# A change to a kernel

A Trainium2 kernel in raw Bass. Each change is traced through the code before it is run; then its result is given, and at the end why.

## The inputs

From the reference program:

~~~python
D_MODEL = 1024
BATCH = 1
SEQ = 256
DEPTH = 2
N_MIXERS = 3
D_FF = 2816
RMS_EPS = 1e-6
S5_WIDTH = D_MODEL
S5_GROUP = 16
S5_GROUPS = S5_WIDTH // S5_GROUP
S5_STATE = 64
S5_CHUNK = 128
S5_DT_MIN = 1e-3
S5_DT_MAX = 1e-1
SB_HEAD_DIM = 64
SB_HEADS = D_MODEL // SB_HEAD_DIM
SB_BLOCK = 128
LRU_WIDTH = D_MODEL
LRU_BLOCK_WIDTH = 256
LRU_BLOCKS = LRU_WIDTH // LRU_BLOCK_WIDTH
LRU_CONV = 4
LRU_C = 8.0
N_S5 = len(range(0, DEPTH, N_MIXERS))
N_SB = len(range(1, DEPTH, N_MIXERS))
N_LRU = len(range(2, DEPTH, N_MIXERS))
kernel_name = "hybrid_s5_stickbreak_rglru_macaron"
~~~

The reference program's inputs, by name, type and shape:

~~~text
x: float32 [1, 256, 1024]
ffn1_norm: float32 [2, 1024]
ffn1_w_in: float32 [2, 1024, 5632]
ffn1_w_out: float32 [2, 2816, 1024]
mix_norm: float32 [2, 1024]
ffn2_norm: float32 [2, 1024]
ffn2_w_in: float32 [2, 1024, 5632]
ffn2_w_out: float32 [2, 2816, 1024]
final_norm: float32 [1024]
s5_w_in: float32 [1, 1024, 1024]
s5_lam_re: float32 [1, 64, 64]
s5_lam_im: float32 [1, 64, 64]
s5_log_dt: float32 [1, 64]
s5_b_re: float32 [1, 64, 64, 16]
s5_b_im: float32 [1, 64, 64, 16]
s5_c_re: float32 [1, 64, 16, 64]
s5_c_im: float32 [1, 64, 16, 64]
s5_d: float32 [1, 1024]
s5_w_out: float32 [1, 1024, 2048]
sb_w_qkv: float32 [1, 1024, 3072]
sb_w_out: float32 [1, 1024, 1024]
lru_w_in: float32 [0, 1024, 2048]
lru_conv_w: float32 [0, 4, 1024]
lru_conv_b: float32 [0, 1024]
lru_w_a: float32 [0, 4, 256, 256]
lru_b_a: float32 [0, 4, 256]
lru_w_x: float32 [0, 4, 256, 256]
lru_b_x: float32 [0, 4, 256]
lru_lambda: float32 [0, 1024]
lru_w_out: float32 [0, 1024, 1024]
~~~

## The kernel

This version passes the check below. Parts that the changes do not touch are left out, as marked.

~~~python
import math
from contextlib import ExitStack
import concourse.bass as bass
from concourse import mybir
F32, F32R, BF16, I32 = mybir.dt.float32, mybir.dt.float32r, mybir.dt.bfloat16, mybir.dt.int32
ALU = mybir.AluOpType
ACT = mybir.ActivationFunctionType
P = 128
SEQ = 256
D = 1024
DF = 2816
KB = D // P
NF = DF // P
EPS = 1e-6
RAW = 3
RING = 4
FFN_UNITS = 3 * NF
S5_IN, S5_OUT = KB, 2 * KB
FFN_BASE = [0, FFN_UNITS + S5_IN + S5_OUT]
S5_BASE = FFN_UNITS
FFN_BASE += [FFN_BASE[1] + FFN_UNITS]
ATT_BASE = FFN_BASE[2] + FFN_UNITS
FFN_BASE += [ATT_BASE + 4 * KB]
UNITS = FFN_BASE[3] + FFN_UNITS
BODY = 4
TURNS = (NF - 2) // BODY
assert (NF - 2) % BODY == 0 and (3 * BODY) % RAW == 0 and (3 * BODY) % RING == 0
GROUP, STATE = 16, 64
PAIRS = 32
CH = 2 * GROUP
STEPS = 4
CHUNKS = SEQ // STEPS
QUARTERS = 4
QP = PAIRS // QUARTERS
ROTATIONS = [(0, 1), (2, 3), (4, 5), (6, 7), (8, 9), (10, 11)]
assert 2 ** len(ROTATIONS) == CHUNKS
HEAD = 64
NEG = -1e30
TWO_PI = 2 * math.pi
# ... lines 40 to 42 left out
def gate_unit(base, f):
    return base + 3 * f - 1
def trunk(nc, x_in, gains, wstream, lam_re, lam_im, log_dt, b_re, b_im, c_re, c_im, skip, out):
    with ExitStack() as ctx:
        def sb(name, shape, dt=F32):
            return ctx.enter_context(nc.sbuf_tensor(name, shape, dt))
        def sem(name):
            return ctx.enter_context(nc.semaphore(name))
        raw = sb("raw", [P, RAW, D])
        w_hi = sb("w_hi", [P, RING, D], F32R)
        w_lo = sb("w_lo", [P, RING, D], F32R)
# ... lines 54 to 64 left out
        ident = sb("ident", [P, P])
# ... lines 66 to 68 left out
        with nc.sbuf_tensor("low_part", [P, 4096], F32) as low:
            pass
        m_hi = sb("m_hi", [P, KB, SEQ], F32R)
        m_lo = sb("m_lo", [P, KB, SEQ], F32R)
        with nc.sbuf_tensor("s5_memory", [P, 26 * 1024], F32) as arena:
            pass
# ... lines 75 to 81 left out
        c_raw = arena[:, 1024:2048].rearrange("p (r a h) -> p r a h", r=2, a=PAIRS)
        prep_tmp = [low[:, 2048 * k:2048 * k + 2048].rearrange("p (a j h) -> p a j h", a=PAIRS, j=STEPS)
                    for k in range(2)]
        powers = arena[:, 2048:2560].rearrange("p (w r a k) -> p w r a k", w=2, r=2, a=PAIRS)
# ... lines 86 to 111 left out
        acc = ctx.enter_context(nc.psum_tensor("acc", [P, 4, 512], F32))
        gu = ctx.enter_context(nc.psum_tensor("gu", [P, 2, 512], F32))
        mx = ctx.enter_context(nc.psum_tensor("mx", [P, 2, 512], F32))
        raw_in = [sem(f"raw_in{s}") for s in range(RAW)]
        hi_ready, lo_ready, unit_done = sem("hi_ready"), sem("lo_ready"), sem("unit_done")
        x_loaded = [sem(f"x_loaded{h}") for h in range(KB // 2)]
        first_half, half_hi, half_lo = sem("first_half"), sem("half_hi"), sem("half_lo")
        gain_loaded, s5_loaded = sem("gain_loaded"), sem("s5_loaded")
        x_ready, ghi_ready, g_ready = sem("x_ready"), sem("ghi_ready"), sem("g_ready")
        sq_ready, sq_added = sem("sq_ready"), sem("sq_added")
        sum_ready, rstd_ready = sem("sum_ready"), sem("rstd_ready")
        root_ready = sem("root_ready")
        acc_ready = sem("acc_ready")
        gu_scaled, silu_ready, h_ready = sem("gu_scaled"), sem("silu_ready"), sem("h_ready")
        hhi_ready, hlo_ready = sem("hhi_ready"), sem("hlo_ready")
        const_ready, eps_ready = sem("const_ready"), sem("eps_ready")
        par_ready, par_act, par_dve = sem("par_ready"), sem("par_act"), sem("par_dve")
        matrices_ready, turned, kernels_done = sem("matrices_ready"), sem("turned"), sem("kernels_done")
        prep_dve, prep_act = sem("prep_dve"), sem("prep_act")
        rot_ready = sem("rot_ready")
        u_scaled, turned_back = sem("u_scaled"), sem("turned_back")
        zeroed, own_done = sem("zeroed"), sem("own_done")
        u_ready, inflow_done, inflow_read = sem("u_ready"), sem("inflow_done"), sem("inflow_read")
        v_scanned, scan_read = sem("v_scanned"), sem("scan_read")
        real_ready, imag_ready = sem("real_ready"), sem("imag_ready")
        y_done, z_ready, z_turned = sem("y_done"), sem("z_ready"), sem("z_turned")
        m_hi_ready, m_ready = sem("m_hi_ready"), sem("m_ready")
        sg_ready, mix_read = sem("sg_ready"), sem("mix_read")
        rcol_done, rcol_ready, v_ready = sem("rcol_done"), sem("rcol_ready"), sem("v_ready")
        att_const, qk_ready, logits_done = sem("att_const"), sem("qk_ready"), sem("logits_done")
        az_ready, ez_ready, ln_ready = sem("az_ready"), sem("ez_ready"), sem("ln_ready")
        sp_ready, arg_done = sem("sp_ready"), sem("arg_done")
        wts_ready, o_done = sem("wts_ready"), sem("o_done")
        out_read = sem("out_read")
        dve_step, pool_step = sem("dve_step"), sem("pool_step")
        xg_ready, y_ready, stored = sem("xg_ready"), sem("y_ready"), sem("stored")
        def z_of(q):
            return u[:, QP * q:QP * (q + 1), :].rearrange("p a c -> p (a c)").rearrange(
                "p (j i h) -> p j i h", j=STEPS, i=4)
        def turned_z(q):
            return (gu, mx)[q // 2][:, q % 2, :].rearrange("p (j t c) -> p t c j", j=STEPS, t=2)
        def two_squares(p):
            return tmp[:, p % 2, 0:2, :].rearrange("p k t -> p (k t)")
        def diagonal(t):
            return bass.AP(t.tensor, t.offset, [list(t.ap[0]), [384, 2], [256, 2], [1, P]])
        scaled_u = ssq[:, :].rearrange("p (t n) -> p t n", t=2)
        def copy_u(copy, q, js):
            for j in js:
                for i in range(4):
                    src = scaled_u[CH * i:CH * (i + 1)].rearrange("p t (c j) -> p t c j", j=STEPS)[:, :, :, j]
                    last = copy(u[CH * j:CH * (j + 1), QP * q:QP * (q + 1), :].rearrange(
                        "p (t i) c -> p t i c", t=2)[:, :, i, :], src)
            return last
        def out_bank(cb):
            return (gu, mx)[cb // 2 % 2][:, cb % 2, 0:SEQ]
        def z_banks(cb):
            return acc[:, 2:4, 0:384] if cb % 2 else mx[:, :, 0:384]
        block = ctx.enter_context(nc.Block())
        def slot(ring, unit):
            return unit % ring
        @block.sync
        def _(sp):
            def load(unit, s, turn):
                if turn is not None:
                    sp.wait_ge(lo_ready, turn)
                sp.dma_start(raw[:, s, :], wstream[unit] if isinstance(unit, int)
                             else wstream[bass.ds(unit, 1)].rearrange("a p n -> (a p) n")).then_inc(raw_in[s], 16)
            def load_x(h):
                sp.dma_start(x[:, 2 * h:2 * h + 2, :], x_in[:, 2 * h:2 * h + 2, :]).then_inc(x_loaded[h], 16)
            sp.dma_start(raw[:, 0, 0:D // 2], wstream[0][:, 0:D // 2]).then_inc(first_half, 16)
            load_x(0)
            sp.dma_start(raw[:, 0, D // 2:D], wstream[0][:, D // 2:D]).then_inc(raw_in[0], 16)
            for h in range(1, KB // 2):
                load_x(h)
            load(1, 1, None)
            load(2, 2, None)
            for unit in range(RAW, 2 * RAW):
                load(unit, unit - RAW, unit - RAW + 1)
            for dst, src in ((par[:, 0, :], lam_re), (par[:, 1, :], lam_im),
                             (par[0:STATE, 2, :], log_dt[0:1, :].broadcast_to([STATE, PAIRS])),
# ... lines 192 to 206 left out
        def _(act):
            def split_hi(unit, s_raw, s_ring, known=None):
                act.wait_ge(raw_in[s_raw], 16 * (known if known is not None else unit // RAW + 1))
                if not isinstance(unit, int) or unit >= RING:
                    act.wait_ge(unit_done, unit - RING + 1)
                act.activation(w_hi[:, s_ring, :], raw[:, s_raw, :], ACT.Copy).then_inc(hi_ready, 1)
            def split_after(done):
                if done + RING < UNITS:
                    n = done + RING
                    split_hi(n, n % RAW, n % RING)
            def silu(n, f):
                act.wait_ge(gu_scaled, NF * n + f + 1)
                act.activation(tmp[:, f % 2, 2, :], tmp[:, f % 2, 0, :], ACT.Silu).then_inc(silu_ready, 1)
            def round_h(n, f):
                act.wait_ge(h_ready, NF * n + f + 1)
                act.activation(h_hi[:, f % 2, :], tmp[:, f % 2, 3, :], ACT.Copy).then_inc(hhi_ready, 1)
            def root(n):
                act.wait_ge(sum_ready, n + 1)
                if n == 0:
                    act.wait_ge(eps_ready, 1)
                else:
                    act.wait_ge(rstd_ready, n)
                act.activation(rstd[:, :], mx[:, 1, 0:SEQ], ACT.Sqrt, scale=1.0 / D,
                               bias=eps[:, :]).then_inc(root_ready, 1)
            def ffn_first(n, norm_index):
                root(norm_index)
                split_after(FFN_BASE[n])
                silu(n, 0)
                round_h(n, 0)
                split_after(FFN_BASE[n] + 1)
            def ffn_second(n):
                g = gate_unit(FFN_BASE[n], 1)
                split_after(g)
                silu(n, 1)
                round_h(n, 1)
                split_after(g + 1)
                split_after(g + 2)
            def ffn_turn(n, i):
                base = FFN_BASE[n]
                for m in range(BODY):
                    g0 = gate_unit(base, 2 + m)
                    f0 = NF * n + 2 + m
                    for k in range(3):
# ... lines 250 to 256 left out
                        n0 = g0 + k + RING
                        if isinstance(i, int) and n0 + 3 * BODY * i >= UNITS:
                            continue
                        act.wait_ge(raw_in[n0 % RAW], (16 * 3 * BODY // RAW) * i + 16 * (n0 // RAW + 1))
                        act.wait_ge(unit_done, 3 * BODY * i + (g0 + k + 1))
                        act.activation(w_hi[:, n0 % RING, :], raw[:, n0 % RAW, :],
                                       ACT.Copy).then_inc(hi_ready, 1)
            def ffn_loop(n, first, last):
                with act.Fori(first, last) as i:
                    ffn_turn(n, i)
            def scaled_block(n, d):
                if n == 0:
                    act.wait_ge(x_loaded[d // 2], 16)
                    act.wait_ge(gain_loaded, 16)
                else:
                    act.wait_ge(x_ready, KB * (n - 1) + d + 1)
                act.activation(g_hi[:, d, :], x[:, d, :], ACT.Copy,
                               scale=gain[:, n, d:d + 1]).then_inc(ghi_ready, 1)
            def squared_pair(n, p):
                two = x[:, 2 * p:2 * p + 2, :].rearrange("p k t -> p (k t)")
                if p == 0:
                    if n:
                        act.wait_ge(sum_ready, n)
                    dst = ssq[:, :]
                else:
                    if p == 3:
                        act.wait_ge(sq_added, 3 * n + 1)
                    dst = two_squares(p)
                act.activation(dst, two, ACT.Square).then_inc(sq_ready, 1)
            def norm_block(n, d):
                scaled_block(n, d)
                if d % 2:
                    squared_pair(n, d // 2)
            def norm(n):
                for d in range(KB):
                    norm_block(n, d)
            def s5_time_steps():
                pr = lambda k: par[:, k, :]
                act.wait_ge(s5_loaded, 16 * 9)
                act.activation(pr(3), pr(2), ACT.Exp).then_inc(par_act, 1)
            def s5_exponentials():
                pr = lambda k: par[:, k, :]
                act.wait_ge(par_ready, 2)
                act.activation(pr(6), pr(4), ACT.Exp).then_inc(par_act, 1)
                act.wait_ge(par_ready, 3)
                act.activation(pr(8), pr(7), ACT.Abs).then_inc(par_act, 1)
                act.activation(pr(9), pr(7), ACT.Sin).then_inc(par_act, 1)
                act.wait_ge(par_ready, 4)
                act.activation(pr(10), pr(8), ACT.Sin).then_inc(par_act, 1)
            def s5_prepare():
                for k in range(1, 16, 2):
                    act.wait_ge(turned, k + 1)
                    act.activation(state_in[k // 8][:, 4 * (k % 8):4 * (k % 8) + 4, :],
                                   mx[:, 1, :].rearrange("p (a s) -> p a s", a=4), ACT.Copy).then_inc(prep_act, 1)
            def s5_mixer():
                b = S5_BASE
                def inputs(q):
                    act.wait_ge(u_scaled, q + 1)
                    copy = lambda dst, src: act.activation(dst, src, ACT.Copy)
                    if q:
                        copy_u(copy, q, (0, 1)).then_inc(u_ready, 1)
                    copy_u(copy, q, (2, 3)).then_inc(u_ready, 1)
                split_after(b)
                split_after(b + 1)
                root(1)
                split_after(b + 2)
                inputs(0)
                split_after(b + 3)
                split_after(b + 4)
                split_after(b + 5)
                inputs(1)
                inputs(2)
                split_after(b + 6)
                inputs(3)
                split_after(b + 7)
                def gelu(q):
                    act.wait_ge(y_done, q + 1)
                    act.activation(z_of(q), acc[:, q, :].rearrange("p (i j h) -> p j i h", i=4, j=STEPS),
                                   ACT.Gelu_apprx_tanh).then_inc(z_ready, 1)
                def round_z(q):
                    act.wait_ge(z_turned, q + 1)
                    act.activation(m_hi[:, 2 * q:2 * q + 2, :].rearrange("p t (c j) -> p t c j", j=STEPS),
                                   turned_z(q), ACT.Copy).then_inc(m_hi_ready, 2)
                gelu(0)
                gelu(1)
                gelu(2)
                round_z(0)
                round_z(1)
                gelu(3)
                round_z(2)
                round_z(3)
                for cb in range(KB):
                    if cb:
                        norm_block(2, cb - 1)
                    split_after(b + KB + 2 * cb)
                    act.wait_ge(unit_done, b + KB + 2 * cb + 2)
                    act.activation(tmp[:, cb % 2, 2, :], gu[:, cb % 2, SEQ:2 * SEQ],
                                   ACT.Sigmoid).then_inc(sg_ready, 1)
                    split_after(b + KB + 2 * cb + 1)
                norm_block(2, KB - 1)
            def attention():
                b = ATT_BASE
                for k in range(3):
                    split_after(b + k)
                root(4)
                for k in range(3, KB):
                    split_after(b + k)
                q_ = b + KB
                def values(t, half):
                    act.activation(v[:, t, 512 * half:512 * half + 512], acc[:, 2 * t + half, :], ACT.Copy,
                                   scale=r_col[:, t:t + 1]).then_inc(v_ready, 1)
                def exponential(cb):
                    act.wait_ge(logits_done, cb + 1)
                    if cb >= 2:
                        act.wait_ge(sp_ready, cb - 1)
                    act.activation(az[:, cb % 2], z_banks(cb), ACT.Abs).then_inc(az_ready, 1)
                    act.wait_ge(az_ready, cb + 1)
                    act.activation(ez[:, :, :], az[:, cb % 2], ACT.Exp, scale=-1.0).then_inc(ez_ready, 1)
                def logarithm(cb):
                    act.wait_ge(ez_ready, cb + 1)
                    act.activation(az[:, cb % 2], ez[:, :, :], ACT.Ln, bias=1.0).then_inc(ln_ready, 1)
                def weights(cb):
                    act.wait_ge(arg_done, cb + 1)
                    if cb:
                        act.wait_ge(o_done, cb)
                    act.activation(wts[:, :, :], z_banks(cb), ACT.Exp).then_inc(wts_ready, 1)
                act.wait_ge(rcol_ready, 1)
                values(0, 0)
# ... lines 385 to 394 left out
                for cb in range(KB):
# ... lines 396 to 404 left out
                    act.wait_ge(o_done, cb + 1)
                    act.activation(m_hi[:, cb, :], acc[:, cb % 2, 0:SEQ], ACT.Copy).then_inc(m_hi_ready, 1)
                for cb in range(KB):
                    if cb:
# ... lines 409 to 411 left out
            def last_squares():
                for d in range(KB):
                    act.wait_ge(x_ready, 5 * KB + d + 1)
                    act.activation(squares_out[:, d, :], x[:, d, :], ACT.Square).then_inc(sq_ready, 1)
            act.dma_start(gain[:, :, :], gains).then_inc(gain_loaded, 16)
            half = slice(0, D // 2)
            act.wait_ge(first_half, 16)
            act.activation(w_hi[:, 0, half], raw[:, 0, half], ACT.Copy).then_inc(half_hi, 1)
            scaled_block(0, 0)
            scaled_block(0, 1)
            half = slice(D // 2, D)
            act.wait_ge(raw_in[0], 16)
            act.activation(w_hi[:, 0, half], raw[:, 0, half], ACT.Copy).then_inc(hi_ready, 1)
            for d in range(2, KB):
                scaled_block(0, d)
# ... lines 427 to 460 left out
        def _(dve):
            count = [0]
            def step(ins):
                count[0] += 1
                ins.then_inc(dve_step, 1)
                dve.wait_ge(dve_step, count[0])
            def split_lo(n):
                dve.wait_ge(hi_ready, n + 1)
                dve.tensor_tensor(w_lo[:, n % RING, :], raw[:, n % RAW, :], w_hi[:, n % RING, :].bitcast(F32),
                                  ALU.subtract).then_inc(lo_ready, 1)
            def split_after(done):
                if done + RING < UNITS:
                    split_lo(done + RING)
            def scale_gu(m, wait_units):
                dve.wait_ge(unit_done, wait_units)
                dve.tensor_tensor(tmp[:, m, 0:2, :], gu[:, m, :].rearrange("p (r t) -> p r t", r=2),
                                  rstd[:, :].unsqueeze(1).broadcast_to([P, 2, SEQ]), ALU.mult).then_inc(gu_scaled, 1)
            def hidden(m, n_f):
                dve.wait_ge(gu_scaled, n_f)
                dve.wait_ge(silu_ready, n_f)
                dve.tensor_tensor(tmp[:, m, 3, :], tmp[:, m, 2, :], tmp[:, m, 1, :], ALU.mult).then_inc(h_ready, 1)
                dve.wait_ge(h_ready, n_f)
                dve.wait_ge(hhi_ready, n_f)
                dve.tensor_tensor(h_lo[:, m, :], tmp[:, m, 3, :], h_hi[:, m, :].bitcast(F32),
                                  ALU.subtract).then_inc(hlo_ready, 1)
            def ffn_first(n, norm_index):
                root(norm_index)
                scale_gu(0, FFN_BASE[n] + 2)
                split_after(FFN_BASE[n])
                hidden(0, NF * n + 1)
                split_after(FFN_BASE[n] + 1)
            def ffn_second(n):
                g = gate_unit(FFN_BASE[n], 1)
                split_after(g)
                scale_gu(1, g + 2)
                hidden(1, NF * n + 2)
                split_after(g + 1)
            def ffn_turn(n, i):
                base = FFN_BASE[n]
                for m in range(BODY):
                    g0 = gate_unit(base, 2 + m)
                    f1 = BODY * i + (NF * n + 2 + m + 1)
                    for k in (-1, 0, 1):
# ... lines 504 to 510 left out
                        dve.tensor_tensor(w_lo[:, n0 % RING, :], raw[:, n0 % RAW, :],
                                          w_hi[:, n0 % RING, :].bitcast(F32),
                                          ALU.subtract).then_inc(lo_ready, 1)
            def ffn_loop(n, first, last):
                with dve.Fori(first, last) as i:
                    ffn_turn(n, i)
            def root(n):
                dve.wait_ge(root_ready, n + 1)
                dve.reciprocal(rstd[:, :], rstd[:, :]).then_inc(rstd_ready, 1)
                dve.wait_ge(rstd_ready, n + 1)
            def low_part(n, d):
                dve.wait_ge(ghi_ready, KB * n + d + 1)
                dve.scalar_tensor_tensor(g_lo[:, d, :], x[:, d, :], gain[:, n, d:d + 1], g_hi[:, d, :].bitcast(F32),
                                         ALU.mult, ALU.subtract).then_inc(g_ready, 1)
            def ffn_update(n, bank):
                if bank < 3:
                    dve.wait_ge(acc_ready, 3 * n + bank + 1)
                else:
                    dve.wait_ge(unit_done, FFN_BASE[n] + FFN_UNITS)
                two = x[:, 2 * bank:2 * bank + 2, :].rearrange("p k t -> p (k t)")
                dve.scalar_tensor_tensor(two, acc[:, bank, :], 0.5, two, ALU.mult, ALU.add).then_inc(x_ready, 2)
            def norm(n, layer):
                for bank in range(5):
                    if bank < 4:
                        ffn_update(layer, bank)
                    if bank:
                        dve.wait_ge(x_ready, KB * (n - 1) + 2 * bank)
                        low_part(n, 2 * bank - 2)
                        low_part(n, 2 * bank - 1)
            def s5_prepare():
                def copy_turned(k):
                    dve.wait_ge(turned, k + 1)
                    dve.tensor_copy(state_in[k // 8][:, 4 * (k % 8):4 * (k % 8) + 4, :],
                                    mx[:, 0, :].rearrange("p (a s) -> p a s", a=4)).then_inc(prep_dve, 1)
                for k in range(0, 8, 2):
                    copy_turned(k)
                dve.wait_ge(zeroed, 1)
                for k in range(8):
                    dve.wait_ge(kernels_done, k + 1)
                    src = mx[0:CH, k % 2, :].rearrange("p (a s) -> p a s", a=4)
                    for j in range(STEPS):
                        last = dve.tensor_copy(toep[CH * j:CH * (j + 1), 4 * k:4 * k + 4, CH * j:P],
                                               src[:, :, 0:P - CH * j])
                    last.then_inc(prep_dve, 1)
                for k in range(8, 16, 2):
                    copy_turned(k)
            def s5_scale_u(q):
                dve.wait_ge(unit_done, S5_BASE + 2 * q + 2)
                if q:
                    dve.wait_ge(u_ready, 2 * q)
                else:
                    dve.wait_ge(rot_ready, 1)
                dve.tensor_tensor(scaled_u, acc[:, q, :].rearrange("p (t n) -> p t n", t=2),
                                  rstd[:, :].unsqueeze(1).broadcast_to([P, 2, SEQ]), ALU.mult).then_inc(u_scaled, 1)
                if q == 0:
                    dve.wait_ge(u_scaled, 1)
                    copy_u(dve.tensor_copy, 0, (0, 1)).then_inc(u_ready, 1)
            def s5_scan(q):
                dve.wait_ge(inflow_done, q + 1)
                if q:
                    dve.wait_ge(scan_read, q)
                    dve.wait_ge(real_ready, q)
                else:
                    dve.wait_ge(hlo_ready, NF)
                re, im = ((gu, mx)[q % 2][:, r, :] for r in range(2))
                cos, sin = (rot[:, r, QP * q:QP * (q + 1), :].rearrange("p a c -> p (a c)") for r in range(2))
                decay = rho[:, QP * q:QP * (q + 1), :].rearrange("p a c -> p (a c)")
                dve.tensor_tensor(mod[:, 0, :], re, cos, ALU.mult)
                step(dve.tensor_tensor(mod[:, 1, :], im, sin, ALU.mult))
                dve.tensor_tensor(mod[:, 0, :], mod[:, 0, :], mod[:, 1, :], ALU.add).then_inc(turned_back, 1)
                dve.tensor_tensor(mod[:, 2, :], im, cos, ALU.mult)
                dve.wait_ge(turned_back, 2 * q + 1)
                dve.tensor_tensor_scan(mod[:, 1, :], decay, mod[:, 0, :], 0.0, ALU.mult, ALU.add).then_inc(v_scanned, 1)
                step(dve.tensor_tensor(mod[:, 3, :], re, sin, ALU.mult))
                dve.sem_inc(inflow_read, 1)
                dve.tensor_tensor(mod[:, 2, :], mod[:, 2, :], mod[:, 3, :], ALU.subtract).then_inc(turned_back, 1)
                dve.wait_ge(turned_back, 2 * q + 2)
                dve.tensor_tensor_scan(mod[:, 3, :], decay, mod[:, 2, :], 0.0, ALU.mult, ALU.add).then_inc(v_scanned, 1)
            def s5_real(q):
                dve.wait_ge(v_scanned, 2 * q + 2)
                real = u[:, QP * q:QP * (q + 1), :]
                dve.wait_ge(own_done, q + 1)
                dve.memset(real[:, :, 0:1], 0.0)
                cos, sin = (rot[:, r, QP * q:QP * (q + 1), :].rearrange("p a c -> p (a c)") for r in range(2))
                dve.tensor_tensor(mod[:, 0, :], mod[:, 1, :], cos, ALU.mult)
                step(dve.tensor_tensor(mod[:, 2, :], mod[:, 3, :], sin, ALU.mult))
                a_, b_ = (mod[:, k, :].rearrange("p (a c) -> p a c", a=QP)[:, :, 0:CHUNKS - 1] for k in (0, 2))
                dve.tensor_tensor(real[:, :, 1:CHUNKS], a_, b_, ALU.subtract).then_inc(real_ready, 1)
            def s5_low(q):
                dve.wait_ge(m_hi_ready, 2 * q + 2)
                m = (t[:, 2 * q:2 * q + 2, :].rearrange("p t (c j) -> p t c j", j=STEPS) for t in (m_lo, m_hi))
                lo, hi = m
                for t in range(2):
                    last = dve.tensor_tensor(lo[:, t], turned_z(q)[:, t], hi[:, t].bitcast(F32), ALU.subtract)
                last.then_inc(m_ready, 2)
            def s5_mixer():
                b = S5_BASE
                split_after(b)
                split_after(b + 1)
                root(1)
                split_after(b + 2)
                s5_scale_u(0)
                split_after(b + 3)
                s5_scale_u(1)
                split_after(b + 4)
                split_after(b + 5)
                s5_scan(0)
                s5_real(0)
                s5_scale_u(2)
                s5_scan(1)
                s5_real(1)
                s5_scale_u(3)
                s5_scan(2)
                s5_real(2)
                s5_scan(3)
                s5_low(0)
                s5_low(1)
                s5_real(3)
                split_after(b + 6)
                split_after(b + 7)
                s5_low(2)
                s5_low(3)
                for cb in range(KB):
                    split_after(b + KB + 2 * cb)
                    dve.wait_ge(sg_ready, cb + 1)
                    if cb >= 2:
                        dve.wait_ge(x_ready, KB + cb - 1)
                    dve.tensor_tensor(tmp[:, cb % 2, 3, :], gu[:, cb % 2, 0:SEQ], tmp[:, cb % 2, 2, :],
                                      ALU.mult).then_inc(mix_read, 1)
                    dve.wait_ge(mix_read, cb + 1)
                    dve.tensor_tensor(x[:, cb, :], x[:, cb, :], tmp[:, cb % 2, 3, :], ALU.add).then_inc(x_ready, 1)
                    split_after(b + KB + 2 * cb + 1)
                    if cb:
                        low_part(2, cb - 1)
                low_part(2, KB - 1)
            def attention():
                b = ATT_BASE
                for k in range(3):
                    split_after(b + k)
                root(4)
                for k in range(3, KB):
                    split_after(b + k)
                dve.wait_ge(rcol_done, 1)
                dve.tensor_copy(r_col[:, :], mx[:, 0, 0:2]).then_inc(rcol_ready, 1)
                def scale_qk(cb):
                    dve.wait_ge(unit_done, b + KB + 2 * cb + 2)
                    dve.scalar_tensor_tensor(qk[:, cb % 2, 0, :], gu[:, cb % 2, 0:SEQ], HEAD ** -0.5, rstd[:, :],
                                             ALU.mult, ALU.mult)
                    dve.tensor_tensor(qk[:, cb % 2, 1, :], gu[:, cb % 2, SEQ:2 * SEQ], rstd[:, :],
                                      ALU.mult).then_inc(qk_ready, 1)
                def softplus(cb):
                    dve.wait_ge(ln_ready, cb + 1)
                    step(dve.scalar_tensor_tensor(sp_[:, :, :], z_banks(cb), 0.0, az[:, cb % 2], ALU.max, ALU.add))
                    diag = diagonal(sp_[:, :, :])
                    step(dve.tensor_tensor(diag, diag, keep[:, :].unsqueeze(1).unsqueeze(1).broadcast_to([P, 2, 2, P]),
                                           ALU.mult))
                    if cb:
                        dve.wait_ge(arg_done, cb)
                    step(dve.tensor_copy(sp_hi[:, :, :], sp_[:, :, :]))
                    dve.tensor_tensor(sp_lo[:, :, :], sp_[:, :, :], sp_hi[:, :, :].bitcast(F32),
                                      ALU.subtract).then_inc(sp_ready, 1)
                def low_o(cb):
                    dve.wait_ge(m_hi_ready, KB + cb + 1)
                    dve.tensor_tensor(m_lo[:, cb, :], acc[:, cb % 2, 0:SEQ], m_hi[:, cb, :].bitcast(F32),
                                      ALU.subtract).then_inc(m_ready, 1)
                q_ = b + KB
                split_after(q_)
# ... lines 678 to 701 left out
            dve.memset(eps[:, :], EPS).then_inc(eps_ready, 1)
            for h, ready, done in ((0, half_hi, half_lo), (1, hi_ready, lo_ready)):
                half = slice(D // 2 * h, D // 2 * (h + 1))
                dve.wait_ge(ready, 1)
                dve.tensor_tensor(w_lo[:, 0, half], raw[:, 0, half], w_hi[:, 0, half].bitcast(F32),
                                  ALU.subtract).then_inc(done, 1)
                low_part(0, 2 * h)
# ... lines 709 to 749 left out
        def _(pe):
            def three(dst, unit_slot, cols, hi, lo, start, stop, check=False):
                a, b_ = w_hi[:, unit_slot, cols], w_lo[:, unit_slot, cols]
                pe.matmul(dst, a, hi, start=start, stop=False, skip_group_check=check)
                pe.matmul(dst, a, lo, start=False, stop=False, skip_group_check=check)
                return pe.matmul(dst, b_, hi, start=False, stop=stop, skip_group_check=check)
            def column_unit(dst, s):
                for kb in range(KB):
                    last = three(dst, s, slice(P * kb, P * kb + P), g_hi[:, kb, :], g_lo[:, kb, :],
                                 kb == 0, kb == KB - 1)
                last.then_inc(unit_done, 1)
            def two_units(bank, n, ready, first, hi, lo, kbs=range(KB)):
                for kb in kbs:
                    if kb == 0:
                        pe.wait_ge(lo_ready, n + 2)
                    pe.wait_ge(ready, first + kb + 1)
                    for r in range(2):
                        mm = three(bank[:, SEQ * r:SEQ * (r + 1)], (n + r) % RING, slice(P * kb, P * kb + P),
                                   hi[:, kb, :], lo[:, kb, :], kb == 0 and r == 0, kb == KB - 1, check=True)
                        if kb == KB - 1:
                            mm.then_inc(unit_done, 1)
            def down_unit(s, m, first=False, last_block=False):
                for d in range(KB):
                    mm = three(acc[:, d // 2, SEQ * (d % 2):SEQ * (d % 2 + 1)], s, slice(P * d, P * d + P),
                               h_hi[:, m, :], h_lo[:, m, :], first and d % 2 == 0, last_block, check=True)
                    if last_block and d % 2 and d < KB - 1:
                        mm.then_inc(acc_ready, 1)
                mm.then_inc(unit_done, 1)
            def squares(n):
                pe.wait_ge(sq_added, 3 * (n + 1))
                if n == 0:
                    pe.wait_ge(const_ready, 1)
                pe.matmul(mx[:, 1, 0:SEQ], ones[:, :], ssq[:, 0:SEQ], start=True, stop=False)
                pe.matmul(mx[:, 1, 0:SEQ], ones[:, :], ssq[:, SEQ:2 * SEQ], start=False, stop=True).then_inc(sum_ready, 1)
            def ffn_first(n, norm_index):
                if n:
# ... lines 786 to 793 left out
                else:
                    pe.wait_ge(half_lo, 1)
                    for kb in range(KB):
                        if kb == KB // 2:
                            pe.wait_ge(lo_ready, 1)
                        pe.wait_ge(g_ready, kb + 1)
                        mm = three(gu[:, 0, 0:SEQ], 0, slice(P * kb, P * kb + P), g_hi[:, kb, :], g_lo[:, kb, :],
                                   kb == 0, kb == KB - 1)
                    mm.then_inc(unit_done, 1)
                    pe.wait_ge(lo_ready, 2)
                    for kb in range(KB):
                        mm = three(gu[:, 0, SEQ:2 * SEQ], 1, slice(P * kb, P * kb + P), g_hi[:, kb, :], g_lo[:, kb, :],
# ... lines 806 to 809 left out
            def ffn_second(n):
# ... lines 811 to 815 left out
                if n == 3:
                    pe.wait_ge(x_ready, 5 * KB)
                pe.wait_ge(lo_ready, g + 1)
                column_unit(gu[:, 1, 0:SEQ], g % RING)
                pe.wait_ge(lo_ready, g + 2)
                column_unit(gu[:, 1, SEQ:2 * SEQ], (g + 1) % RING)
                pe.wait_ge(lo_ready, g + 3)
                pe.wait_ge(hlo_ready, NF * n + 1)
                down_unit((g + 2) % RING, 0, first=True)
            def ffn_loop(n, first, last):
                base = FFN_BASE[n]
                with pe.Fori(first, last) as i:
                    for m in range(BODY):
                        g0 = gate_unit(base, 2 + m)
                        f0 = NF * n + 2 + m
                        pe.wait_ge(gu_scaled, BODY * i + (f0 - 1))
                        pe.wait_ge(lo_ready, 3 * BODY * i + (g0 + 1))
                        column_unit(gu[:, m % 2, 0:SEQ], g0 % RING)
                        pe.wait_ge(lo_ready, 3 * BODY * i + (g0 + 2))
                        column_unit(gu[:, m % 2, SEQ:2 * SEQ], (g0 + 1) % RING)
                        pe.wait_ge(lo_ready, 3 * BODY * i + (g0 + 3))
                        pe.wait_ge(hlo_ready, BODY * i + f0)
                        down_unit((g0 + 2) % RING, (m + 1) % 2)
            def ffn_tail(n):
                g = gate_unit(FFN_BASE[n], NF - 1)
                pe.wait_ge(lo_ready, g + 4)
                pe.wait_ge(hlo_ready, NF * n + NF)
                down_unit((g + 3) % RING, (NF - 1) % 2, last_block=True)
            def s5_prepare():
                pe.wait_ge(matrices_ready, 1)
                pe.wait_ge(const_ready, 1)
                def turn(k):
                    for a in range(4):
                        mm = pe.transpose(mx[:, k % 2, P * a:P * (a + 1)], b_pow[:, k // 8, 4 * (k % 8) + a, :],
                                          ident[:, :])
                    mm.then_inc(turned, 1)
                for k in range(8):
# ... lines 853 to 855 left out
                for k in range(8):
                    if k == 1:
                        pe.wait_ge(prep_act, 4)
                    else:
                        pe.wait_ge(prep_dve, 4 + max(k - 1, 0))
                    for a in range(4):
                        pair = 4 * k + a
                        for r in range(2):
                            pe.matmul(mx[0:CH, k % 2, P * a:P * a + CH], b_pow[:, r, pair, 3 * CH:4 * CH],
                                      c_zero[:, r, pair, :], start=a == 0 and r == 0, stop=False,
                                      skip_group_check=True)
                        for r in range(2):
                            pe.matmul(mx[0:CH, k % 2, P * a + CH:P * (a + 1)], b_pow[:, r, pair, 3 * CH:4 * CH],
                                      state_out[:, r, pair, 0:3 * CH], start=False, stop=False, skip_group_check=True)
                    mm = pe.matmul(mx[0:CH, k % 2, :].rearrange("p (a s) -> p a s", a=4)[:, :, 0:CH],
                                   ident[0:CH, 0:CH], skip_diag[:, 4 * k:4 * k + 4, :], start=False, stop=True,
                                   skip_group_check=True)
                    mm.then_inc(kernels_done, 1)
                for k in range(8, 16):
                    if k == 8:
                        pe.wait_ge(prep_dve, 11)
                    elif k % 2 == 0:
                        pe.wait_ge(prep_dve, 8 + k // 2)
                    elif k == 9:
                        pe.wait_ge(prep_dve, 12)
                    else:
                        pe.wait_ge(prep_act, k // 2)
                    turn(k)
            def s5_inflow(q):
                pe.wait_ge(u_ready, 2 * q + 2)
                if q >= 2:
                    pe.wait_ge(inflow_read, q - 1)
                bank = (gu, mx)[q % 2]
                for a in range(QP):
                    for r in range(2):
                        mm = pe.matmul(bank[:, r, CHUNKS * a:CHUNKS * (a + 1)], state_in[r][:, QP * q + a, :],
                                       u[:, QP * q + a, :], start=True, stop=True)
                mm.then_inc(inflow_done, 1)
                for a in range(QP):
                    mm = pe.matmul(y_of(q, a), u[:, QP * q + a, :], toep[:, QP * q + a, :],
                                   start=a % 4 == 0, stop=False, skip_group_check=True)
                mm.then_inc(own_done, 1)
            def y_of(q, a):
                rows = slice(CHUNKS * (a // 4), CHUNKS * (a // 4 + 1))
                return acc[rows, q, P * (a % 4):P * (a % 4 + 1)]
            def s5_outflow(q):
                pe.wait_ge(real_ready, q + 1)
                pe.wait_ge(imag_ready, q + 1)
                for a in range(QP):
                    for r in range(2):
                        state = (u[:, QP * q + a, :], state_im[:, q % 2, a, :])[r]
                        mm = pe.matmul(y_of(q, a), state, state_out[:, r, QP * q + a, :],
                                       start=False, stop=r == 1, skip_group_check=True)
                mm.then_inc(y_done, 1)
            def s5_turn(q):
                pe.wait_ge(z_ready, q + 1)
                zq = u[:, QP * q:QP * (q + 1), :].rearrange("p a c -> p (a c)")
                for j in range(STEPS):
                    mm = pe.transpose((gu, mx)[q // 2][:, q % 2, P * j:P * (j + 1)], zq[:, P * j:P * (j + 1)], ident[:, :])
                mm.then_inc(z_turned, 1)
            def s5_mixer():
                b = S5_BASE
                def project(k):
                    pe.wait_ge(lo_ready, b + k + 1)
                    column_unit(acc[:, k // 2, SEQ * (k % 2):SEQ * (k % 2 + 1)], (b + k) % RING)
                two_units(acc[:, 0, :], b, g_ready, KB, g_hi, g_lo)
                project(2)
                squares(1)
                project(3)
                project(4)
                project(5)
                project(6)
                s5_inflow(0)
                s5_inflow(1)
                project(7)
                s5_outflow(0)
                s5_inflow(2)
                s5_outflow(1)
                s5_inflow(3)
                s5_outflow(2)
                s5_turn(0)
                s5_turn(1)
                two_units(gu[:, 0, :], b + KB, m_ready, 0, m_hi, m_lo, range(4))
                s5_outflow(3)
                s5_turn(2)
                s5_turn(3)
                two_units(gu[:, 0, :], b + KB, m_ready, 0, m_hi, m_lo, range(4, KB))
                for cb in range(1, KB):
                    n = b + KB + 2 * cb
                    if cb == 1:
                        pe.wait_ge(m_ready, KB)
                    if cb >= 2:
                        pe.wait_ge(mix_read, cb - 1)
                    for r in range(2):
                        pe.wait_ge(lo_ready, n + r + 1)
                        output_unit(gu[:, cb % 2, SEQ * r:SEQ * (r + 1)], (n + r) % RING)
            def output_unit(dst, s):
                for kb in range(KB):
                    mm = three(dst, s, slice(P * kb, P * kb + P), m_hi[:, kb, :], m_lo[:, kb, :],
                               kb == 0, kb == KB - 1)
                mm.then_inc(unit_done, 1)
            def attention():
                b = ATT_BASE
                for kb in range(KB):
                    pe.wait_ge(lo_ready, b + kb + 1)
                    pe.wait_ge(g_ready, 4 * KB + kb + 1)
                    s = (b + kb) % RING
                    for t in range(2):
                        gh, gl = g_hi[:, kb, P * t:P * (t + 1)], g_lo[:, kb, P * t:P * (t + 1)]
                        for half in range(2):
                            if kb == 0:
                                pe.wait_ge(x_ready, 3 * KB + 2 * (2 * t + half) + 2)
                            cols = slice(512 * half, 512 * half + 512)
                            dst = acc[:, 2 * t + half, :]
                            pe.matmul(dst, gh, w_hi[:, s, cols], start=kb == 0, stop=False)
                            pe.matmul(dst, gh, w_lo[:, s, cols], start=False, stop=False)
                            mm = pe.matmul(dst, gl, w_hi[:, s, cols], start=False, stop=kb == KB - 1)
                    mm.then_inc(unit_done, 1)
                    if kb == 2:
                        squares(4)
                pe.wait_ge(rstd_ready, 5)
                for t in range(2):
                    mm = pe.matmul(mx[:, 0, t:t + 1], rstd[0:1, P * t:P * (t + 1)], ones[0:1, 0:1],
                                   start=True, stop=True)
                mm.then_inc(rcol_done, 1)
                def project(cb, r):
                    n = b + KB + 2 * cb + r
                    pe.wait_ge(lo_ready, n + 1)
                    if cb >= 2:
                        pe.wait_ge(qk_ready, cb - 1)
                    column_unit(gu[:, cb % 2, SEQ * r:SEQ * (r + 1)], n % RING)
                def logits(cb):
                    pe.wait_ge(qk_ready, cb + 1)
                    if cb == 0:
                        pe.wait_ge(rcol_ready, 1)
                    elif cb == 1:
                        pe.wait_ge(v_ready, 4)
                    else:
                        pe.wait_ge(wts_ready, cb - 1)
                    z = z_banks(cb)
                    for hh in range(2):
                        rows = slice(HEAD * hh, HEAD * (hh + 1))
                        q_, k_ = qk[rows, cb % 2, 0, :], qk[rows, cb % 2, 1, :]
                        pe.matmul(z[:, hh, 0:SEQ], k_[:, 0:P], q_, start=True, stop=False, skip_group_check=True)
                        mm = pe.matmul(z[:, hh, SEQ:384], k_[:, P:SEQ], q_[:, P:SEQ], start=False, stop=False,
                                       skip_group_check=True)
                    mm.then_inc(logits_done, 1)
                def arguments(cb):
                    pe.wait_ge(sp_ready, cb + 1)
                    z = z_banks(cb)
                    for hh in range(2):
                        args = [(z[:, hh, 0:P], ident_b[:, :], big_b[:, :]),
                                (z[:, hh, SEQ:384], ident_b[:, :], big_b[:, :])]
                        for s_ in (sp_hi[:, hh, :], sp_lo[:, hh, :]):
                            args += [(z[:, hh, 0:SEQ], ntri, s_[:, 0:SEQ]), (z[:, hh, P:SEQ], nones, s_[:, SEQ:384]),
                                     (z[:, hh, SEQ:384], ntri, s_[:, SEQ:384])]
                        for k, (dst, a, m_) in enumerate(args):
                            mm = pe.matmul(dst, a, m_, start=False, stop=k == len(args) - 1, skip_group_check=True)
                    mm.then_inc(arg_done, 1)
                def outputs(cb):
                    pe.wait_ge(wts_ready, cb + 1)
                    if cb >= 2:
                        pe.wait_ge(m_ready, KB + cb - 1)
                    for hh in range(2):
                        c0 = P * cb + HEAD * hh
                        dst = acc[HEAD * hh:HEAD * (hh + 1), cb % 2, 0:SEQ]
                        pe.matmul(dst, v[:, 0, c0:c0 + HEAD], wts[:, hh, 0:SEQ], start=True, stop=False,
                                  skip_group_check=True)
                        mm = pe.matmul(dst[:, P:SEQ], v[:, 1, c0:c0 + HEAD], wts[:, hh, SEQ:384], start=False,
                                       stop=True, skip_group_check=True)
                    mm.then_inc(o_done, 1)
                def first_outputs(pair, kbs):
                    n = b + 3 * KB + 2 * pair
                    pe.wait_ge(lo_ready, n + 2)
                    pe.wait_ge(qk_ready, KB)
                    if pair:
                        pe.wait_ge(wts_ready, KB - 1)
                    for kb in kbs:
                        pe.wait_ge(m_ready, KB + kb + 1)
                        for r in range(2):
                            mm = three(out_bank(2 * pair + r), (n + r) % RING, slice(P * kb, P * kb + P),
# ... lines 1037 to 1067 left out
                for cb in range(4, KB):
                    n = b + 3 * KB + cb
                    pe.wait_ge(lo_ready, n + 1)
                    pe.wait_ge(x_ready, 4 * KB + cb - 3)
                    output_unit(out_bank(cb), n % RING)
            def last_sum():
                for d in range(KB):
                    pe.wait_ge(sq_ready, 24 + d + 1)
                    mm = pe.matmul(mx[:, 1, 0:SEQ], ones[:, :], squares_out[:, d, :], start=d == 0, stop=d == KB - 1)
                mm.then_inc(sum_ready, 1)
# ... lines 1078 to 1095 left out
            def step(ins):
                count[0] += 1
                ins.then_inc(pool_step, 1)
                pool.wait_ge(pool_step, count[0])
            def norm(n):
                for p in range(1, KB // 2):
                    pool.wait_ge(sq_ready, 4 * n + p + 1)
                    if p > 1:
                        pool.wait_ge(sq_added, 3 * n + p - 1)
                    pool.tensor_tensor(ssq[:, :], ssq[:, :], two_squares(p), ALU.add).then_inc(sq_added, 1)
            def halves(fn):
                for g2 in range(2):
                    fn(slice(STATE * g2, STATE * (g2 + 1)), slice(GROUP * g2, GROUP * (g2 + 1)))
            def times(dst_re, dst_im, re, im, l_re, l_im, t, conj):
                tt = pool.tensor_tensor
                step(tt(t[0], re, l_re, ALU.mult))
                step(tt(t[1], im, l_im, ALU.mult))
                step(tt(dst_re, t[0], t[1], ALU.add if conj else ALU.subtract))
                step(tt(t[0], im, l_re, ALU.mult))
                step(tt(t[1], re, l_im, ALU.mult))
                step(tt(dst_im, t[0], t[1], ALU.subtract if conj else ALU.add))
# ... lines 1117 to 1248 left out
PREP_TURN = 4
# ... lines 1250 to 1253 left out
    def put(block):
        stream[at[0]] = block
        at[0] += 1
    def columns(w, c):
        put(w[:, P * c:P * (c + 1)].reshape(KB, P, P).transpose(1, 0, 2).reshape(P, D))
    def ffn(w_in, w_out):
        for f in range(NF):
            columns(w_in, f)
            columns(w_in, NF + f)
            if f:
                put(w_out[P * (f - 1):P * f])
        put(w_out[P * (NF - 1):])
# ... lines 1266 to 1282 left out
    def block_vector(g):
        return g.reshape(KB, P).T
    def states(m):
        m = m.reshape(PAIRS, 2, STATE, *m.shape[2:])
        return m.transpose(1, 2, 0, *range(3, m.ndim)).reshape(P, PAIRS, *m.shape[3:])
# ... lines 1288 to 1303 left out
def kernel(**inputs):
# ... lines 1305 to 1309 left out
    for name, a in lay_out({k: np.asarray(v) for k, v in inputs.items()}).items():
        a = np.ascontiguousarray(a)
        arrays[f"{name}_dram"] = a
        args.append(nc.dram_tensor(f"{name}_dram", a.shape, mybir.dt.from_np(a.dtype), kind="ExternalInput").ap())
    out = nc.dram_tensor("out_dram", (P, KB, SEQ), F32, kind="ExternalOutput").ap()
# ... lines 1315 to 1318 left out
~~~

## The check

Each version is built for the chip and then run in the instruction-level simulator with its race detector on. The run must end, and the outputs must be finite and agree with the reference within bounds. A version can fail by a data race, a semaphore race, a deadlock, NaN or inf, wrong values, a read of memory that it has not written, or a refusal by the build. The simulator fills memory that was never written with NaN and refuses most reads of bytes that still belong to an earlier tile. The race detector takes semaphore waits and drains, with what follows from them, as order. Queue order serves between TensorE's matmuls and transposes, except in the row-tile case below; on another engine it does not order a compute instruction's write after an earlier compute instruction's read, whatever the distance. It also counts as data races, when nothing orders them, two engines on one PSUM bank and 32-partition quadrant, reads included; two matmuls from different row tiles of one tiling mode into one bank and quadrant; and two Pool instructions in which different Q7 cores both read or both write the same 16 partitions, the cores being counted from each operand's start partition. A wait on an engine's compute instruction covers its earlier compute instructions. Most reads of SBUF or PSUM bytes last written under another tensor's name are refused, padding included.

## Change 1, to the kernel above

~~~diff
--- before.py
+++ after.py
@@ -339,9 +339,9 @@
                                    turned_z(q), ACT.Copy).then_inc(m_hi_ready, 2)
                 gelu(0)
                 gelu(1)
-                gelu(2)
                 round_z(0)
                 round_z(1)
+                gelu(2)
                 gelu(3)
                 round_z(2)
                 round_z(3)
@@ -614,12 +614,12 @@
                 s5_scale_u(1)
                 split_after(b + 4)
                 split_after(b + 5)
+                s5_scale_u(2)
                 s5_scan(0)
                 s5_real(0)
-                s5_scale_u(2)
                 s5_scan(1)
+                s5_scale_u(3)
                 s5_real(1)
-                s5_scale_u(3)
                 s5_scan(2)
                 s5_real(2)
                 s5_scan(3)
@@ -909,6 +909,7 @@
                 mm.then_inc(y_done, 1)
             def s5_turn(q):
                 pe.wait_ge(z_ready, q + 1)
+                pe.wait_ge(inflow_read, (3, 4)[q // 2])
                 zq = u[:, QP * q:QP * (q + 1), :].rearrange("p a c -> p (a c)")
                 for j in range(STEPS):
                     mm = pe.transpose((gu, mx)[q // 2][:, q % 2, P * j:P * (j + 1)], zq[:, P * j:P * (j + 1)], ident[:, :])
@@ -932,10 +933,26 @@
                 s5_inflow(2)
                 s5_outflow(1)
                 s5_inflow(3)
-                s5_outflow(2)
                 s5_turn(0)
                 s5_turn(1)
-                two_units(gu[:, 0, :], b + KB, m_ready, 0, m_hi, m_lo, range(4))
+                s5_outflow(2)
+                pe.wait_ge(lo_ready, b + KB + 2)
+                for part in range(2):
+                    for kb in range(4):
+                        if part == 0:
+                            pe.wait_ge(m_hi_ready, kb + 1)
+                        elif kb % 2 == 0:
+                            pe.wait_ge(m_ready, kb + 1)
+                        for r in range(2):
+                            dst, w = gu[:, 0, SEQ * r:SEQ * (r + 1)], (b + KB + r) % RING
+                            cols = slice(P * kb, P * kb + P)
+                            if part == 0:
+                                for w_ in (w_hi, w_lo):
+                                    pe.matmul(dst, w_[:, w, cols], m_hi[:, kb, :], start=kb == 0 and r == 0 and w_ is w_hi,
+                                              stop=False, skip_group_check=True)
+                            else:
+                                pe.matmul(dst, w_hi[:, w, cols], m_lo[:, kb, :], start=False, stop=False,
+                                          skip_group_check=True)
                 s5_outflow(3)
                 s5_turn(2)
                 s5_turn(3)
~~~

### Trace

1. The diff, hunk by hunk.
 - ACT `s5_mixer`: `gelu(2)` moves behind `round_z(0)` and `round_z(1)`. It touches acc bank 2, u quarter 2, gu banks 0 and 1, `m_hi`, `z_ready`, `m_hi_ready`.
 - DVE `s5_mixer`: `s5_scale_u(2)` moves ahead of `s5_scan(0)`, and `s5_scale_u(3)` ahead of `s5_real(1)`. They touch acc banks 2 and 3, `ssq`, `u_scaled`.
 - PE `s5_turn`: a new wait `inflow_read >= 3` for q 0 and 1, and 4 for q 2 and 3.
 - PE `s5_mixer`: `s5_outflow(2)` moves behind `s5_turn(0)` and `s5_turn(1)`. The first `two_units` call on gu bank 0 becomes a two-part loop: part 0 multiplies `w_hi` and `w_lo` by `m_hi` under `m_hi_ready`; part 1 multiplies `w_hi` by `m_lo` under `m_ready`.

2. ACT order. Can `round_z(0)` ahead of `gelu(2)` form a cycle? `round_z(0)` waits `z_turned >= 1`, raised by `s5_turn(0)`, which now stands before `s5_outflow(2)` on PE. The turn needs `z_ready >= 1` from `gelu(0)`, and that needs `y_done >= 1` from `s5_outflow(0)`. `gelu(2)` needs `y_done >= 3` from `s5_outflow(2)`, which waits only `real_ready >= 3` and `imag_ready >= 3`. None of these runs back to `gelu(2)`, on the printed lines. The lines of `s5_imaginary` are left out, so Pool's own waits are not visible.

3. `s5_scale_u(2)` before `s5_scan(0)`. It waits `unit_done >= S5_BASE + 6` and `u_ready >= 4`. The first `two_units` gives b+2 and `project(2)` to `project(5)` give b+6, all before `s5_inflow(0)` on PE. `u_ready` gets 1 from DVE and 1 from ACT for q=0, then 2 from ACT `inputs(1)`, making 4. `inputs(1)` follows ACT `split_after(b+5)`, which needs `unit_done >= b+6` and raw unit b+9. The load of b+9 needs `lo_ready >= b+7`, given by DVE `split_after(b+2)`. All of these come earlier, so the wait ends. Value 4 also covers the copies that read `ssq` for q=1, so overwriting it is ordered.

4. `s5_scale_u(3)` before `s5_real(1)`. It waits `unit_done >= b+8`, from `project(7)`, which PE issues after `s5_inflow(1)` and before `s5_outflow(0)`; and `u_ready >= 6`, from `inputs(2)` after `u_scaled >= 3`. `project(7)` needs `lo_ready >= b+8`, met by DVE `split_after(b+3)`. PE later stops at `s5_outflow(1)` for `real_ready >= 2`, but by then `project(7)` is done. No cycle. The reuse of `mod` keeps its own waits: `s5_scan(2)` still has `scan_read >= 2` and `real_ready >= 2`.

5. The new wait in `s5_turn`. `s5_turn(0)` writes gu bank 0 and `s5_turn(1)` gu bank 1, last used by `s5_inflow(2)`. Do the reads by `s5_scan(2)` precede? In the scan, `step(dve.tensor_tensor(mod[:, 3, :], re, sin, ALU.mult))` is the last reader of the pair, its wait covers the earlier reads, and `dve.sem_inc(inflow_read, 1)` follows. Value 3 therefore means the scans of q=0, 1 and 2 have finished with the banks. For q 2 and 3 the banks are mx 0 and 1, last read by `s5_scan(3)`, hence 4. Deadlock is excluded too, since `s5_scan(2)` needs `inflow_done >= 3`, issued earlier on PE.

6. `s5_outflow(2)` later on PE: it accumulates in acc bank 2, opened by `s5_inflow(2)`. The turns write gu only, so no `start` clears acc bank 2's bits in between. The group survives.

7. The replaced `two_units`. The old loop's gate was `pe.wait_ge(ready, first + kb + 1)` with `ready` = `m_ready`. At kb=0 it demanded `m_ready >= 1`. Because `s5_low(q)` raises `m_ready` by 2 at its end, that meant `s5_low(0)` had finished. Part 0 now runs `pe.wait_ge(m_hi_ready, kb + 1)`: at kb=0, `m_hi_ready >= 1`, satisfied when `round_z(0)` adds 2.
 What did the removed wait protect besides `m_lo`? The destination is `gu[:, 0, SEQ * r:SEQ * (r + 1)]`, gu bank 0. `turned_z(0)` is `(gu, mx)[0][:, 0, :]`, the same bank. Its readers are `round_z(0)` on ACT and, in `s5_low(0)`, `dve.tensor_tensor(lo[:, t], turned_z(q)[:, t], hi[:, t].bitcast(F32), ALU.subtract)` on DVE for t=0 and 1.

8. Is `s5_low(0)` ordered before part 0 by some other line?
 - `m_hi_ready >= 1` orders PE after ACT's read only. `s5_low(0)` itself waits `m_hi_ready >= 2`, the same increment, so both become ready together.
 - `pe.wait_ge(lo_ready, b + KB + 2)` is b+10, the increment of `split_lo(b+9)`, which is DVE `split_after(b+5)`, issued before `s5_scan(0)`. That covers nothing later.
 - `s5_outflow(2)` waits `real_ready >= 3`, raised by `s5_real(2)`. DVE's order is `s5_real(2)`, `s5_scan(3)`, `s5_low(0)`, so the low part comes afterwards.
 - `inflow_read >= 3` comes from `s5_scan(2)`, earlier still.
 - `imag_ready` comes from code left out; imaginary quarter 2 precedes `s5_scan(3)`'s use of `mod` through `scan_read`, so `imag_ready >= 3` has no printed dependence on `s5_low(0)`.
 The first `m_ready` wait is in part 1, after 16 matmuls of part 0 have already written the bank. Nothing orders the read of gu bank 0 by DVE before PE's write.

9. What the overlap does. The matmul at kb=0, r=0, `w_hi` has `start=True` and overwrites columns 0 to 255 of gu bank 0, where `turned_z(0)` still lies; r=1 overwrites columns 256 to 511. `s5_low(0)` would subtract `m_hi` from partial products. The Trainium skill's page on PSUM also states that a TensorE write and a VectorE read of one bank and quadrant at once is a collision. `s5_low(1)` reads gu bank 1, which part 0 does not write, so only q=0 is exposed.

10. Remaining operands: `m_hi` and `m_lo` are F32R moving operands, as in `output_unit`; `start` is given once for the bank, and the later `range(4, KB)` call continues the group and closes it with `stop`. Weight slots of b+8 and b+9 are held until `unit_done`. These close.

11. Weighing. The reordered waits end and the counts agree, so no hang precedes this. The unordered pair in gu bank 0, DVE's `turned_z(0)` read against PE's part 0, exists on every schedule, since no wait links them. Wrong low parts would be its consequence, but the race detector meets the pair first. The forecast is a data race.

Verdict before the run: it fails with a data race (chance of passing: 4 in 100).

### Result

The version failed with a data race.

~~~text
PsumBankConflict: PSUM bank conflict (core 0): DVE READ(gu) and the earlier PE WRITE(gu) both use PSUM bank 4, partitions 0-31, and nothing orders them: the earlier instruction is PE instruction #2148 and engine DVE is only synchronized with PE instructions through #2112.
Prior Instruction I-4062 :  PE Matmult out=[dt.float32@gu_set+256:[[1024, 128], [1, 256]]] in=[dt.float32r@m_hi_set+768:[[2048, 128], [1, 256]], dt.float32r@w_lo_set+3456:[[4096, 128], [1, 128]]] start_tensor_calc=False stop_tensor_calc=False tile_size=(128, 128) tile_position=(0, 0) 
Current Instruction I-1752 : DVE TensorTensor wait:S[m_hi_ready]>=2 out=[dt.float32r@m_lo_set:[[2048, 128], [1, 256]]] in=[dt.float32@gu_set:[[1024, 128], [1, 64], [128, 4]], dt.float32@m_hi_set:[[2048, 128], [1, 256]]] op=AluOpType.subtract 
~~~

## Trying a fix

Steps 7 and 8 found this. The DVE subtract waiting m_hi_ready>=2 is s5_low(0); bank 4 is gu bank 0; PE I-4062, reading m_hi_set+768 with w_lo_set+3456, is part 0's kb=3, r=1 matmul. PE needs m_ready>=2 before part 0; later kb need not wait for s5_low(1).

~~~diff
--- before.py
+++ after.py
@@ -938,4 +938,5 @@
                 s5_outflow(2)
                 pe.wait_ge(lo_ready, b + KB + 2)
+                pe.wait_ge(m_ready, 2)
                 for part in range(2):
                     for kb in range(4):
~~~

s5_low(0) raises m_ready by 2 on its last subtract, so the new wait covers both DVE reads of gu bank 0. Its inputs come from s5_turn(0), s5_inflow(3) and s5_real(2), none behind the wait, so no printed cycle appears. s5_low(1) reads gu bank 1, which part 0 leaves alone. The remaining risk is a second fault hidden by this one, most likely in the left-out Pool lines after the reordering. Chance of passing: 90 in 100.

The patched version passed the check.

The pass confirms that the wait cures the race and that the reordered program ends with values within bounds; the patched version was not run on a chip. It gives up the overlap of part 0 with `s5_scan(3)` and `s5_low(0)`, so the `m_hi_ready` waits at kb=0 and 1 no longer decide anything. Part 0 may still run before `s5_low(1)`. The same wait at kb=0 of part 0, ahead of its first matmul, would give the same order. No reordered hunk was tested alone.

## Why change 1 failed

The rule is in the check: two engines on one PSUM bank and quadrant need an order, reads included. Before the change, the `m_ready >= 1` wait in `two_units` supplied it, because `s5_low(0)` raises `m_ready` only after its last read.

A chip could be harmed too (not run): the `start=True` matmul can overwrite the values that DVE still needs, and the Trainium skill's PSUM page makes simultaneous access a collision.

The trace in hindsight. Steps 7 and 8 decided it, and they hold: the removed wait had a second duty, and no printed wait replaced it. The recount agrees: `s5_low(0)` adds 2, part 0 has 4 × 2 × 2 = 16 matmuls, and `lo_ready` b+10 comes from DVE's `split_after(b + 5)`, before `s5_scan(0)`. Steps 2 and 8 leaned on left-out Pool lines for `imag_ready`; the race report settled that nothing from there ordered the pair. That the reordered waits of steps 2 to 4 end is supported by the patched version, which keeps them and passed.

To carry over. When a consumer's wait is swapped for an earlier one so that it starts sooner, list every access by another engine, read or write, to its destination PSUM bank and quadrants that the old wait also covered, including a second reader released by the same increment as the new wait.
